# A change to a kernel

A Trainium2 kernel in raw Bass. Each change is traced through the code before it is run; then its result is given, and at the end why.

## The inputs

From the reference program:

~~~python
D_MODEL = 1024
BATCH = 1
SEQ = 512
DEPTH = 2
GRID_W = 64
CTX_LEN = 256
NORM_EPS = 1e-6
HEAD_DIM = D_MODEL // 16
GLA_HEADS = 4
GLA_DV = HEAD_DIM
GLA_DK = HEAD_DIM // 2
GLA_GATE_RANK = 16
GLA_TAU = 16.0
GLA_CHUNK = 64
NAT_HEADS = 4
NAT_DH = HEAD_DIM
NAT_WIN_R = 8
NAT_WIN_C = 16
DIFF_HEADS = 4
DIFF_DH = HEAD_DIM
Q_BLOCK = 128
ROPE_BASE = 10000.0
PEER_HEADS = 8
PEER_NKEYS = 128
PEER_EXPERTS = PEER_NKEYS * PEER_NKEYS
PEER_QDIM = 128
PEER_HALF = PEER_QDIM // 2
PEER_TOPK = 16
PEER_TOKEN_BLOCK = 128
GLA_WIDTH = GLA_HEADS * GLA_DV
NAT_WIDTH = NAT_HEADS * NAT_DH
DIFF_WIDTH = DIFF_HEADS * 2 * DIFF_DH
MIX_WIDTH = GLA_WIDTH + NAT_WIDTH + DIFF_WIDTH
PROJ_SIZES = (GLA_HEADS * GLA_DK, GLA_HEADS * GLA_DK, GLA_WIDTH, GLA_WIDTH, GLA_GATE_RANK, GLA_GATE_RANK,
              NAT_WIDTH, NAT_WIDTH, NAT_WIDTH, DIFF_WIDTH, DIFF_WIDTH, DIFF_WIDTH)
PROJ_WIDTH = sum(PROJ_SIZES)
kernel_name = "hybrid_gla_natten_diffattn_peer_dit"
def setup_inputs(seed: int = 0) -> dict:
    key = jax.random.key(seed)
    ks = jax.random.split(key, 21)
    D = D_MODEL
    def nrm(k, shape, s):
        return jax.random.normal(k, shape, jnp.float32) * s
    return {
        "x": nrm(ks[0], (BATCH, SEQ, D), 1.0),
        "c": nrm(ks[1], (BATCH, D), 1.0),
        "ctx": nrm(ks[2], (BATCH, CTX_LEN, D), 1.0),
        "c_ctx": nrm(ks[3], (D,), 1.0),
        "ada_w": nrm(ks[4], (DEPTH, D, 6 * D), 0.5 * D ** -0.5),
        "ada_b": nrm(ks[5], (DEPTH, 6 * D), 0.01),
        "norm1_g": 1.0 + nrm(ks[6], (DEPTH, D), 0.02),
        "norm2_g": 1.0 + nrm(ks[7], (DEPTH, D), 0.02),
        "w_in": nrm(ks[8], (DEPTH, D, PROJ_WIDTH), D ** -0.5),
        "gla_gate_up": nrm(ks[9], (DEPTH, 2, GLA_GATE_RANK, GLA_HEADS * GLA_DK), GLA_GATE_RANK ** -0.5),
        "gla_gate_b": 1.0 + nrm(ks[10], (DEPTH, 2, GLA_HEADS * GLA_DK), 0.1),
        "gla_norm_g": 1.0 + nrm(ks[11], (DEPTH, GLA_WIDTH), 0.02),
        "nat_rpb": nrm(ks[12], (DEPTH, NAT_HEADS, 2 * NAT_WIN_R - 1, 2 * NAT_WIN_C - 1), 0.1),
        "diff_lambda": nrm(ks[13], (DEPTH, 4, DIFF_DH), 0.1),
        "diff_norm_g": 1.0 + nrm(ks[14], (DEPTH, DIFF_WIDTH), 0.02),
        "w_out": nrm(ks[15], (DEPTH, MIX_WIDTH, D), MIX_WIDTH ** -0.5),
        "peer_wq": nrm(ks[16], (DEPTH, D, PEER_HEADS * PEER_QDIM), D ** -0.5),
        "peer_subkeys": nrm(ks[17], (DEPTH, 2, PEER_NKEYS, PEER_HALF), PEER_HALF ** -0.5),
        "peer_u": nrm(ks[18], (DEPTH, PEER_EXPERTS, D), D ** -0.5),
        "peer_v": nrm(ks[19], (DEPTH, PEER_EXPERTS, D), PEER_HEADS ** -0.5),
        "final_g": 1.0 + nrm(ks[20], (D,), 0.02),
    }
def setup_inputs(seed=0):
    import zlib
    import numpy as np
    out = dict(_drawn_inputs(seed))
    spreads = {}
    factors = {'ada_b': 3.184,
     'norm1_g': 5.821,
     'norm2_g': 15.387,
     'gla_gate_b': 5.074,
     'gla_norm_g': 8.0,
     'nat_rpb': 8.0,
     'diff_lambda': 5.866,
     'diff_norm_g': 37.867,
     'final_g': 8.747}
    for name, (base, spread) in spreads.items():
        noise = np.random.default_rng([zlib.crc32(name.encode()), seed]).standard_normal(out[name].shape)
        drawn = base * np.exp(spread * noise) if base else spread * noise
        out[name] = jnp.asarray(drawn.astype(out[name].dtype))
    for name, factor in factors.items():
        out[name] = (out[name] * factor).astype(out[name].dtype)
    return out
~~~

## The kernel

This version passes the check below. Parts that the changes do not touch are left out, as marked.

~~~python
from contextlib import ExitStack
from math import exp as _exp
import numpy as np
import concourse.bass as bass
from concourse import mybir
ALU = mybir.AluOpType
ACT = mybir.ActivationFunctionType
F32 = mybir.dt.float32
U8 = mybir.dt.uint8
U32 = mybir.dt.uint32
AX_X = mybir.AxisListType.X
P = 128
D = 1024
KD = D // P
DEPTH = 2
# ... lines 16 to 37 left out
RING = 8
# ... lines 39 to 69 left out
    def sem(self, name):
        s = self.stack.enter_context(self.nc.semaphore(f"{self.name}_{name}"))
        self.sems.append(s)
        return s
# ... lines 74 to 107 left out
        self.eng, self.sem, self.count = eng, sem, 0
# ... lines 109 to 122 left out
def ada_strips(nc, m, acc, w, k):
    for strip in range(4):
        mm = nc.tensor.matmul(acc[32 * strip:32 * strip + 2], m.silu[:, :, k], w[:, 512 * strip:512 * strip + 512],
# ... lines 126 to 135 left out
def setup(nc, m, PR, HT, first_w, scratch):
    with Stage(nc, "setup") as st:
# ... lines 138 to 145 left out
        acc = st.ps("acc", [P, 512])
# ... lines 147 to 153 left out
        with nc.Block() as block:
# ... lines 155 to 168 left out
            def _(act):
# ... lines 170 to 186 left out
                for stream in range(2):
                    act.wait_ge(spreads, stream + 1)
                    nc.scalar.activation(sh[:, stream].rearrange("p (a n) -> p a n", a=2), spread[:, 0:2], ACT.Copy).then_inc(shifts, 1)
                act.wait_ge(squared, NT)
            @block.tensor
            def _(pe):
# ... lines 193 to 196 left out
                for k in range(KD):
                    pe.wait_ge(ada[k], 16)
                    ada_strips(nc, m, acc, w[:, k], k).then_inc(used, 1)
# ... lines 200 to 210 left out
            def _(dve):
# ... lines 212 to 221 left out
                for strip in range(4):
                    row = rows[32 * strip:32 * strip + 2]
                    nc.vector.tensor_tensor(row, row, acc[32 * strip:32 * strip + 2], ALU.add).then_inc(added, 1)
# ... lines 225 to 231 left out
def norm_modulate(nc, m, l, gain, which, t0, t1, HT, st, block, ht, rows_of, H=None, after=None, ready=False):
    sc, sh, g, junk = rows_of[:, 0:2], rows_of[:, 2:4], rows_of[:, 4], rows_of[:, 5]
    stat = st.sb("stat", [P, 4, NT])
    own = H is None
    h = st.sb("h", [P, 2, D]) if own else H
    tr = st.ps("htr", [P, 2, 2, 512])
    rows, ssq, mean, root, inv = (st.sem(x) for x in ("mod_rows", "ssq", "mean", "root", "inv"))
    coef, hs, hb, trs, shifts = (st.sem(x) for x in ("coef", "hscaled", "h", "htr", "shifts"))
    ev0, ev1 = ht
    tiles = list(range(t0, t1))
# ... lines 242 to 253 left out
    def _(act):
# ... lines 255 to 260 left out
        for i, t in enumerate(tiles):
            act.wait_ge(trs, i + 1)
            nc.scalar.activation(HT[:, 0:4, t * P:(t + 1) * P], tr[:, i % 2, 0].rearrange("p (k n) -> p k n", n=P),
                                 ACT.Copy).then_inc(ev0, 1)
    @block.vector
    def _(dve):
# ... lines 267 to 280 left out
        def evacuate(i):
            t = tiles[i]
            dve.wait_ge(trs, i + 1)
            nc.vector.tensor_copy(HT[:, 4:8, t * P:(t + 1) * P],
                                  tr[:, i % 2, 1].rearrange("p (k n) -> p k n", n=P)).then_inc(ev1, 1)
        for i, t in enumerate(tiles):
            if own and i >= 2:
                dve.wait_ge(trs, i - 1)
            nc.vector.scalar_tensor_tensor(out=h[:, i % 2 if own else t], in0=m.X[:, t], scalar=stat[:, 3, t:t + 1],
                                           in1=sc[:, 0 if t < CT else 1], op0=ALU.mult, op1=ALU.mult).then_inc(hs, 1)
# ... lines 291 to 294 left out
    def _(pool):
        if not ready:
            pool.wait_ge(shifts, 16 * len(streams))
        for i, t in enumerate(tiles):
            pool.wait_ge(hs, i + 1)
# ... lines 300 to 302 left out
    def _(pe):
        for i, t in enumerate(tiles):
            pe.wait_ge(hb, i + 1)
            if i >= 2:
                pe.wait_ge(ev0, i - 1)
                pe.wait_ge(ev1, i - 1)
# ... lines 309 to 314 left out
def project(nc, m, l, HT, PR, w, scratch):
    last = l == DEPTH - 1
    first = l == 0
    WR, BANKS, AR = PROJ_RING, 3, 2
# ... lines 319 to 322 left out
    with Stage(nc, f"proj{l}") as st:
        acc = st.ps("acc", [P, BANKS, 512])
# ... lines 325 to 337 left out
        with nc.Block() as block:
            def product(pe, i):
# ... lines 340 to 351 left out
                for k in range(KD):
                    mm = nc.tensor.matmul(acc[:, i % BANKS, 0:wd], HT[:, k, t * P:(t + 1) * P], w[:, c % WR, k, 0:wd],
# ... lines 354 to 423 left out
            def _(dve):
                for i, (c, t) in enumerate(work):
                    c0, wd, _ = chunks[c]
                    dve.wait_ge(prods, i + 1)
                    nc.vector.tensor_copy(PR[:, t, c0:c0 + wd], acc[:, i % BANKS, 0:wd]).then_inc(ev, 1)
# ... lines 429 to 441 left out
def build(nc, a, out, stop=None, keep=None):
# ... lines 443 to 450 left out
    with ExitStack() as ctx:
# ... lines 452 to 466 left out
        m.ug = [ctx.enter_context(nc.semaphore(f"u_rows{i}")) for i in range(RING)]
        m.vg = [ctx.enter_context(nc.semaphore(f"v_rows{i}")) for i in range(RING)]
# ... lines 469 to 513 left out
def gla_gates(nc, m, l, PR, QT, KT, B, QW, S, orders):
    with Stage(nc, f"gates{l}") as st:
# ... lines 516 to 520 left out
        U = st.sb("U", [P, 2, 256])
        tr = st.ps("tr", [P, 2, 512])
        Z = st.ps("Z", [P, 2, 1024])
        acc = st.ps("acc", [P, 2, 512])
# ... lines 525 to 530 left out
        with nc.Block() as block:
# ... lines 532 to 536 left out
            def _(pe):
                pe.wait_ge(small, 32)
                nc.tensor.transpose(acc[:, 0, 0:2], brow[:], m.small[0:2, 0:2]).then_inc(btr, 1)
# ... lines 540 to 562 left out
                for i, (d, n) in enumerate(steps):
# ... lines 564 to 569 left out
                    nc.tensor.matmul(acc[:, i % 2, 0:256], KN[:, d, t], PR[:, t, GV:GV + 256],
                                     start=True, stop=True).then_inc(upd, 1)
            @block.scalar
            def _(act):
                for t in range(NT):
                    act.wait_ge(trs, t + 1)
                    act.wait_ge(evg, t + 1)
                    nc.scalar.activation(KT[:, t * P:(t + 1) * P], tr[:, t % 2, P:2 * P], ACT.Copy).then_inc(evk, 1)
# ... lines 578 to 593 left out
                for i, (d, n) in enumerate(steps):
                    act.wait_ge(ktr, i + 1)
                    nc.scalar.activation(KN[:, d, orders[d][n]], tr[:, i % 2, 0:P], ACT.Copy).then_inc(kn, 1)
            @block.vector
            def _(dve):
# ... lines 599 to 603 left out
                nc.vector.tensor_copy(bcol[:], acc[:, 0, 0:2]).then_inc(bready, 1)
# ... lines 605 to 632 left out
                for i, (d, n) in enumerate(steps):
                    t = orders[d][n]
                    dve.wait_ge(upd, i + 1)
                    nc.vector.tensor_tensor(U[:, d], acc[:, i % 2, 0:256], m.block, ALU.mult).then_inc(us, 1)
                    dve.wait_ge(us, i + 1)
                    link(nc.vector.scalar_tensor_tensor(out=S[:, d, n + 1], in0=S[:, d, n], scalar=tot[:, d, t:t + 1],
                                                        in1=U[:, d], op0=ALU.mult, op1=ALU.add))
def level_half(ap, s, half):
    return ap.rearrange("p (n a s) -> p n a s", a=2, s=s)[:, :, half]
def gla_scores(nc, m, l, t0, PR, Y, QT, KT, B, QW, S, orders):
    tiles = [(d, t) for d in range(2) for t in range(t0, NT)]
    n_dir = NT - t0
    BANKS = 6
    OPERANDS_AT, EVACUATE_AT = 1, 3
    with Stage(nc, f"glascore{l}") as st:
# ... lines 648 to 656 left out
        masked, zeroed, subs, absd, decays, khat, qf, qexp, scs, cps, outs, ev0, ev1, chain = (st.sem(x) for x in (
            "masks", "zeroed", "subs", "absd", "decays", "khat", "qf", "qexp", "scores", "copies", "outs", "ev0", "ev1", "chain"))
        head_rows = [slice(32 * h, 32 * h + 32) for h in range(HEADS)]
        with nc.Block() as block:
# ... lines 661 to 667 left out
            def _(act):
# ... lines 669 to 674 left out
                def expand(n):
# ... lines 676 to 680 left out
                    for h, rows in enumerate(head_rows):
                        nc.scalar.activation(Q[rows, n % 2, NLEV - 1, h], QT[rows, t * P:(t + 1) * P], ACT.Copy)
                    act.wait_ge(qf, n + 1)
                    for h, rows in enumerate(head_rows):
                        ins = nc.scalar.activation(Q[rows, n % 2, 0:NLEV - 1, h], QF[rows], ACT.Copy)
# ... lines 686 to 689 left out
                for n in range(len(tiles)):
# ... lines 691 to 694 left out
                    if 0 < n <= n_dir:
                        act.wait_ge(outs, n)
                        nc.scalar.activation(Y[:, tiles[n - 1][1], 0:256], O[:, (n - 1) % 2, 0:256], ACT.Copy).then_inc(ev0, 1)
# ... lines 698 to 707 left out
            def _(pe):
                def output(n):
                    d, t = tiles[n]
                    pe.wait_ge(cps, NLEV * (n + 1))
                    if n >= 2:
                        pe.wait_ge(*((ev0, n - 1) if n - 2 < n_dir else (ev1, n - 1 - n_dir)))
# ... lines 714 to 736 left out
            def _(dve):
# ... lines 738 to 754 left out
                def evacuate(n):
                    d, t = tiles[n]
                    if d == 1:
                        dve.wait_ge(outs, n + 1)
                        if n == n_dir:
                            dve.wait_ge(ev0, n_dir)
                        nc.vector.tensor_tensor(Y[:, t, 0:256], Y[:, t, 0:256], O[:, n % 2, 0:256], ALU.add).then_inc(ev1, 1)
# ... lines 762 to 802 left out
def attention(nc, m, l, PR, Y, kind):
# ... lines 804 to 816 left out
    with Stage(nc, f"{kind}{l}") as st:
# ... lines 818 to 847 left out
        with nc.Block() as block:
# ... lines 849 to 934 left out
            def _(act):
                for t in range(NT):
# ... lines 937 to 940 left out
                    for half in range(2):
                        rows = slice(64 * half, 64 * half + 64)
                        ins = nc.scalar.activation(QT[rows, :, half, t * P:(t + 1) * P],
                                                   S[rows, t % 2, 0:CQ * P].rearrange("p (c n) -> p c n", n=P),
                                                   ACT.Copy, scale=64 ** -0.5)
# ... lines 946 to 966 left out
                def final(u):
# ... lines 968 to 970 left out
                    nc.scalar.activation(Y[:, t, y0 + h * dv:y0 + (h + 1) * dv], O[:, u % 2, 0:dv], ACT.Copy, scale=factor)
# ... lines 972 to 976 left out
                for u in range(N):
# ... lines 978 to 983 left out
                    nc.scalar.activation(AT[:, u % 2, 0:n], tr[:, 0, 0:n], ACT.Copy).then_inc(eva, 1)
# ... lines 985 to 1163 left out
            at = link.mark(nc.vector.tensor_tensor(s.hot[:], stretch(s.partf[:, half, heads].rearrange("p (n o) -> p n o", o=1), TOPK),
                                                   bcast(s.iota, 1, HH * TOPK), ALU.is_equal))
            yield
            link.hold(at)
            hot = s.hot[:].rearrange("p (h k) j -> p h k j", h=HH)
            at = link.mark(nc.vector.tensor_tensor(hot, hot, bcast(s.idxf[:, half, a:a + HH], 2, TOPK), ALU.mult))
            yield
            link.hold(at)
            at = link.mark(nc.vector.tensor_reduce(s.sel[:, half, heads], s.hot[:], AX_X, ALU.add))
            yield
        link.hold(at)
        at = link.mark(nc.vector.scalar_tensor_tensor(out=s.sel[:, 2, heads], in0=s.sel[:, 0, heads], scalar=float(NKEYS),
                                                      in1=s.sel[:, 1, heads], op0=ALU.mult, op1=ALU.add))
        yield
        link.hold(at)
        at = link.mark(nc.vector.tensor_scalar(s.chosen[:, place, heads], s.sel[:, 2, heads], float(l * EXPERTS), None, ALU.add))
        yield
        link.hold(at)
        nc.vector.tensor_copy(s.expert[:, place, heads], s.chosen[:, place, heads]).then_inc(sems.chosen, 1)
    dve.wait_ge(sems.soft, j + 1)
    soft = s.soft[:].rearrange("p (h k) -> p h k", k=TOPK)
    at = link.mark(nc.vector.tensor_reduce(s.sums[:, 0], soft, AX_X, ALU.add))
    yield
    link.hold(at)
    at = link.mark(nc.vector.reciprocal(s.sums[:, 1], s.sums[:, 0]))
    yield
    link.hold(at)
    nc.vector.tensor_tensor(s.gate[:, place].rearrange("p (h k) -> p h k", k=TOPK), soft,
                            stretch(s.sums[:, 1].rearrange("p (h o) -> p h o", o=1), TOPK), ALU.mult).then_inc(sems.gated, 1)
def retrieve(nc, dve, link, s, sems, ps, l, j, place):
    for h in range(PH):
        yield from search(nc, dve, link, s, sems, ps, PH * j + h)
    yield from select(nc, dve, link, s, sems, l, j, place)
def softmax_exp(nc, act, s, sems, j):
    act.wait_ge(sems.shifted, j + 1)
    nc.scalar.activation(s.soft[:], s.soft[:], ACT.Exp).then_inc(sems.soft, 1)
def search_sems(st):
    sems = Model()
    sems.queries, sems.keyed, sems.searched, sems.shifted, sems.soft, sems.chosen, sems.gated, sems.chain = (
        st.sem(x) for x in ("queries", "keyed", "searched", "shifted", "soft", "chosen", "gated", "chain"))
    return sems
def experts(nc, m, l, t0, Y, out):
    tiles = list(range(NT - HIDDEN, NT)) + list(range(CT, NT - HIDDEN)) + list(range(t0, CT))
    T = len(tiles)
    n_heads = T * HEADS
    rstat = m.rstat
    GROUPS, GROUP = 32, 4
    RGROUPS = RING // GROUP
    u_rows, v_rows = (m.a[n].rearrange("l e d -> (l e) d") for n in ("peer_u", "peer_v"))
    more = l + 1 < DEPTH
    CW = 256
    CHUNKS = 6 * D // CW
    MOD_AT, MOD_ADD = [4, 10, 16, 22], [56, 104]
# ... lines 1217 to 1223 stand in the diff
    LENT = ALONE // (2 * RING)
    SIDE_STEP, HELD = 6, 6
    SCORES_AT = {0: 0, 20: 1}
    U_ALL, V_ALL = T * SLOTS, T * SLOTS
    TAIL = V_ALL - SLOTS - LAG
    streams = [0, 1] if t0 < CT else [0]
    norm_streams = [0, 1] if t0 < CT else [1]
    with Stage(nc, f"experts{l}") as st:
        s = Model()
        s.U, s.V = st.sb("U", [P, RING, D]), st.sb("V", [P, RING, D])
        w_out, wq = s.U, s.V
        s.H = Y
        s.QT = st.sb("QT", [P, NT, PH, P])
        rows = s.QT[:, 1:NT].rearrange("p t h n -> p t (h n)")
        n_s = len(norm_streams)
        g, sc, sh = rows[:, 0], rows[:, 1:1 + n_s], rows[:, 1 + n_s:1 + 2 * n_s]
        lent = st.sb("lent", [P, KD * TOK])
        HT = lent[:].rearrange("p (k n) -> p k n", n=TOK)
        s.spread, s.part_out = lent[:, 0:P * 32], lent[:, P * 32:P * 32 + D]
        s.G = st.sb("G", [P, 2, D])
        gate_row = s.G
        turn_out = st.sb("YT", [P, 2, KD, P])
        s.ada = turn_out[:].rearrange("p a k n -> p (a k n)").rearrange("p (k c) -> p k c", c=CW)
        s.rows = st.sb("adarows", [2, 2 * CW])
        half_out = st.sb("half", [P, 2, 512])
        gain, s.sub = st.sb("gain", [P, 512]), st.sb("sub", [P, NKEYS])
        stat = st.sb("stat", [P, 3, NT])
        s.val, s.idx = st.sb("val", [P, 2, PH, TOPK]), st.sb("idx", [P, 2, PH, TOPK], U32)
        s.top, s.pos = st.sb("top", [P, PH, TOPK]), st.sb("pos", [P, PH, TOPK], U32)
        s.rest, s.cand = st.sb("rest", [P, 2, NKEYS]), st.sb("cand", [P, 256])
        sub_rows = s.cand[:, 0:NKEYS].rearrange("n (s d) -> n s d", s=2)
        s.idxf, s.part, s.partf = st.sb("idxf", [P, 2, PH, TOPK]), st.sb("part", [P, 2, SLOTS], U32), st.sb("partf", [P, 2, SLOTS])
        s.hot, s.sel = st.sb("hot", [P, SLOTS // 2, TOPK]), st.sb("sel", [P, 3, SLOTS])
        s.soft, s.sums = st.sb("soft", [P, SLOTS]), st.sb("sums", [P, 2, PH])
        s.chosen, s.expert, s.gate = st.sb("chosen", [P, 2, SLOTS]), st.sb("expert", [P, 2, SLOTS], U32), st.sb("gate", [P, 2, SLOTS])
        s.turned = st.sb("turned", [P, 2, P], U32)
        s.dots, s.gelu, s.w = st.sb("dots", [P, 2, SLOTS]), st.sb("gelu", [P, SLOTS]), st.sb("w", [P, SLOTS])
        s.iota = m.iota
        acc = st.ps("acc", [P, 2, 2, 512])
        ps = st.ps("keys", [P, 2, 512])
        tr = st.ps("tr", [P, 512])
        mod = st.ps("mod", [P, 512])
        out_acc, turn = acc[:, 0], acc[:, 1]
        sems = search_sems(st)
        ug, vg = m.ug, m.vg
        st.gathers = ug + vg
        gains, w_in, gate_in, key_in, wq_in, coef_in, shift_in = (st.sem(x) for x in (
            "gains", "wout", "gatein", "keyin", "wq", "coefin", "shiftin"))
        w_in2, wq_in2 = st.sem("wout2"), st.sem("wq2")
        means, roots, normed, coefs, ytrs, turns, ev0, ev1, prods, scaled1, added1 = (st.sem(x) for x in (
            "means", "roots", "normed", "coefs", "subtr", "turns", "ev0", "ev1", "prods", "resid", "xadded"))
        squared, mean, root, hs, qprods, qev, subbed = (st.sem(x) for x in (
            "squared", "mean", "root", "h", "qprods", "qev", "subbed"))
        dots, gelus, weights, sums, scaled, zeroed, gates = (st.sem(x) for x in (
            "dots", "gelus", "weights", "vsums", "scaled", "zeroed", "gates"))
        xdone, next_rows, next_shift, next_coef, next_sq, next_mean, next_root, next_hs = (st.sem(x) for x in (
            "xdone", "nextrows", "nextshift", "nextcoef", "nextsq", "nextmean", "nextroot", "nexth"))
# ... lines 1281 to 1286 stand in the diff
            order += [("y", i), ("h", i - 1)]
        order += [("h", T - 1)]
        place = {what: n for n, what in enumerate(order)}
        between = {0: [], 1: [("y", 2)], 2: [("h", 1), ("y", 3)]}
        for i in range(3, T):
            between[i] = [("h", i - 1)] + ([("y", i + 1)] if i + 1 < T else [])
        next_w = s.QT[:, 0:4].rearrange("p (b t) h n -> p b (t h n)", b=2).rearrange("p b (k n) -> p b k n", k=KD)
        next_sc, next_sh = (s.QT[:, x].rearrange("p h n -> p (h n)") for x in (4, 5))
        next_g = lent[:, P * 32 + D:P * 32 + 2 * D]
        next_h = Y[:, 0]
        next_HT = Y[:, NT - HIDDEN:NT].rearrange("p t d -> p (t d)").rearrange("p (k n) -> p k n", k=KD)
        next_out = half_out[:].rearrange("p a (b n) -> p (a b) n", b=2)
        WIDTHS = [240] * 12 + [PROJ - 12 * 240]
        ROWS_AT = 4 * (T - 1)
        units = [(c, i) for c in range(2) for i in range(HIDDEN - 1)] + [(c, HIDDEN - 1) for c in range(2)]
        units += [(c, i) for c in range(2, len(WIDTHS)) for i in range(HIDDEN)]
        EARLY_UNITS = 2 * (HIDDEN - 1)
        last_unit = {c: max(u for u, x in enumerate(units) if x[0] == c) for c in range(len(WIDTHS))}
        UNITS_AT = [11, 11, 12, 12, 13, 13] + [g for g in range(15, 32) for _ in range(2)]
        BEFORE = len(UNITS_AT)
        TAIL_UNITS_AT = [2 + 2 * n for n in range(len(units) - BEFORE)]
        TURN_AT = [8, 9, 11, 14]
# ... lines 1309 to 1314 stand in the diff
            return [tr[:], mod[:]] if i == 0 else [acc[:, 0, 0], acc[:, 0, 1]]
        def token(k):
            return 32 * (k % GROUP) + k // GROUP
        def u_count(n):
            return 16 * (n // RING + 1 + (LENT if n >= SLOTS else 0))
        def in_u_ring(v):
            return v < ALONE and v // RING % 2 == 1 or v >= TAIL and (v - TAIL) // RING % 2 == 1
        def v_slot(v):
            b = v % RING
            if v < ALONE:
                turn, ring_of = v // (2 * RING) + 1, s.U if in_u_ring(v) else s.V
                return (ring_of[:, b], ug[b], 16 * (SLOTS // RING + turn)) if in_u_ring(v) else (ring_of[:, b], vg[b], 16 * turn)
            if v < TAIL:
                return s.V[:, b], vg[b], 16 * (v // RING - LENT + 1)
            q = (v - TAIL) // (2 * RING) + 1
            if in_u_ring(v):
                return s.U[:, b], ug[b], 16 * (U_ALL // RING + LENT + q)
            return s.V[:, b], vg[b], 16 * (TAIL // RING - LENT + q)
        with nc.Block() as block:
            @block.gpsimd
            def _(pool):
                pool.wait_ge(prods, 2 * T)
                def ask_u(j, k):
                    n = j * SLOTS + k
                    if k in (0, SLOTS // 2):
                        pool.wait_ge(sems.chosen, 2 * j + 1 + 2 * k // SLOTS)
                    if SLOTS <= n < SLOTS + RING:
                        pool.wait_ge(sums, (ALONE - 2 * RING + k) // GROUP + 1)
                    elif n >= RING:
                        pool.wait_ge(dots, n - RING + 1)
                    pool.indirect_dma_start(s.U[:, n % RING], None, u_rows, bass.IndirectOffsetOnAxis(
                        ap=s.expert[:, j % 2, k:k + 1], axis=0)).then_inc(ug[n % RING], 16)
                def ask_v(v):
                    i, e = v // SLOTS, token(v % SLOTS)
                    if v == 0:
                        pool.wait_ge(qprods, 2 * T)
                    if v % SLOTS == 0:
                        pool.wait_ge(turned, i + 1)
                    if v % GROUP == 0:
                        if RING <= v < 2 * RING:
                            pool.wait_ge(dots, SLOTS - RING + v % RING + GROUP)
                        elif TAIL + RING <= v < TAIL + 2 * RING:
                            pool.wait_ge(dots, U_ALL - RING + v % RING + GROUP)
                        elif 2 * RING <= v < ALONE or v >= TAIL + 2 * RING:
                            pool.wait_ge(sums, v // GROUP - 2 * RGROUPS + 1)
                        elif v >= ALONE:
                            pool.wait_ge(sums, v // GROUP - RGROUPS + 1)
                    into, done, _ = v_slot(v)
                    pool.indirect_dma_start(into, None, v_rows, bass.IndirectOffsetOnAxis(
                        ap=s.turned[:, i % 2, e:e + 1], axis=0)).then_inc(done, 16)
                for j in range(T):
                    for k in range(SLOTS):
                        ask_u(j, k)
# ... lines 1368 to 1371 left out
                        elif j >= 2 and (j - 1) * SLOTS + k - LAG >= SLOTS + RING:
                            ask_v((j - 1) * SLOTS + k - LAG)
                    if j == 0:
                        for v in range(RING, ALONE):
# ... lines 1376 to 1378 left out
                for v in range(V_ALL - 2 * RING, V_ALL):
# ... lines 1380 to 1382 left out
            def _(sp):
# ... lines 1384 to 1391 left out
                for x, stream in enumerate(norm_streams):
                    sp.dma_start(sc[:, x], row_bcast(mod_row(m, l, 1 - stream, 4))).then_inc(coef_in, 16)
                for x, stream in enumerate(norm_streams):
                    sp.dma_start(sh[:, x], row_bcast(mod_row(m, l, 1 - stream, 3))).then_inc(shift_in, 16)
                for half, sem in ((0, wq_in), (1, wq_in2)):
                    cols = slice(512 * half, 512 * half + 512)
                    sp.dma_start(wq[:, :, cols], m.a["peer_wq"][l].rearrange("(k p) n -> p k n", p=P)[:, :, cols]).then_inc(sem, 16)
                sp.wait_ge(scaled1, 2 * T)
                for stream in streams:
                    sp.dma_start(s.G[:, stream], row_bcast(mod_row(m, l, stream, 5))).then_inc(gates, 16)
                if not more:
                    sp.wait_ge(qprods, 2 * T)
                    sp.dma_start(final_g, row_bcast(m.a["final_g"])).then_inc(final_in, 16)
                    for i, t in enumerate(tiles):
                        sp.wait_ge(next_hs, i + 1)
                        sp.dma_start(out[0, (t - CT) * P:(t - CT + 1) * P], Y[:, t]).then_inc(final_out, 16)
                    sp.wait_ge(final_out, 16 * T)
                if more:
                    sp.wait_ge(prods, 2 * T)
                    w, b = m.ada_w[l + 1].rearrange("(k p) n -> p k n", p=P), m.ada_b[l + 1:l + 2]
                    for i in range(CHUNKS):
                        if i:
                            sp.wait_ge(modded, i)
                        sp.dma_start(s.ada, w[:, :, i * CW:(i + 1) * CW]).then_inc(adas, 16)
                        if i % 2 == 0:
                            if i:
                                sp.wait_ge(stored, 16 * (i // 2))
                            if i == ROWS_AT:
                                sp.wait_ge(sems.searched, PH * T)
                                sp.dma_start(next_g, row_bcast(m.a["norm1_g"][l + 1])).then_inc(next_rows, 16)
                                sp.dma_start(next_sc, row_bcast(mod_row(m, l + 1, 0, 1))).then_inc(next_rows, 16)
                                sp.dma_start(next_sh, row_bcast(mod_row(m, l + 1, 0, 0))).then_inc(next_shift, 16)
                            for row in range(2):
                                sp.dma_start(s.rows[row:row + 1], b[:, i * CW:(i + 2) * CW]).then_inc(rows_in, 16)
                        else:
                            sp.wait_ge(added, i // 2 + 1)
                            sp.dma_start(m.mods[l + 1][:, (i - 1) * CW:(i + 1) * CW], s.rows[:]).then_inc(stored, 16)
                    sp.wait_ge(stored, 16 * (CHUNKS // 2))
                sp.wait_ge(gates, 16 * len(streams))
            @block.scalar
            def _(act):
                def evacuate(kind, i):
                    act.wait_ge(turns, place[kind, i] + 1)
                    nc.scalar.activation(turned_into(kind, i)[:, 0:4], turn[:, 0].rearrange("p (k n) -> p k n", n=P),
                                         ACT.Copy).then_inc(ev0, 1)
                def square(i):
                    act.wait_ge(added1, 2 * i + 2)
                    nc.scalar.activation(Y[:, tiles[i]], m.X[:, tiles[i]], ACT.Square, accum_out=stat[:, 0, i:i + 1]).then_inc(squared, 1)
                def square_root(i):
                    act.wait_ge(mean, i + 1)
                    nc.scalar.activation(stat[:, 2, i:i + 1], stat[:, 1, i:i + 1], ACT.Sqrt).then_inc(root, 1)
                def queries(i):
                    for b, bank in enumerate(query_banks(i)):
# ... lines 1445 to 1450 stand in the diff
                evacuate("y", 1)
                square(0)
                square_root(0)
                evacuate("h", 0)
                queries(0)
                for i in range(1, T):
                    for what in between[i]:
                        evacuate(*what)
# ... lines 1459 to 1464 stand in the diff
                    queries(i)
                def load_chunk(c):
                    cols = slice(240 * c, 240 * c + WIDTHS[c])
                    act.dma_start(next_w[:, c % 2, :, 0:WIDTHS[c]], m.w_in[l + 1].rearrange("(k p) n -> p k n", p=P)[
                        :, :, cols]).then_inc(next_win[c % 2], 16)
                def next_square(i):
                    act.wait_ge(xdone, i + 1)
                    if i:
                        act.wait_ge(next_sq, i)
                    nc.scalar.activation(half_out[:].rearrange("p a n -> p (a n)"), m.X[:, tiles[i]], ACT.Square,
                                         accum_out=stat[:, 0, i:i + 1]).then_inc(next_sq, 1)
                def next_norm(i):
                    act.wait_ge(next_mean, i + 1)
                    nc.scalar.activation(stat[:, 2, i:i + 1], stat[:, 1, i:i + 1], ACT.Sqrt).then_inc(next_root, 1)
                    act.wait_ge(next_turns, i + 1)
                    for half in range(2):
                        nc.scalar.activation(next_HT[:, 4 * half:4 * half + 4, i * P:(i + 1) * P],
                                             ps[:, half].rearrange("p (k n) -> p k n", n=P), ACT.Copy).then_inc(next_ht, 1)
                def next_unit(u):
                    c, i = units[u]
                    act.wait_ge(next_prods, u + 1)
                    if u >= 4:
                        act.wait_ge(next_stored[u % 4], 16 * (u // 4))
                    else:
                        act.wait_ge(next_sq, HIDDEN)
                    nc.scalar.activation(next_out[:, u % 4, 0:WIDTHS[c]], ps[:, u % 2, 0:WIDTHS[c]], ACT.Copy).then_inc(next_ev, 1)
                    act.wait_ge(next_ev, u + 1)
                    act.dma_start(m.pr[i * P:(i + 1) * P, 240 * c:240 * c + WIDTHS[c]],
                                  next_out[:, u % 4, 0:WIDTHS[c]]).then_inc(next_stored[u % 4], 16)
                    if u == last_unit[c] and c + 2 < len(WIDTHS):
                        load_chunk(c + 2)
                zero = m.iota[:, 0:1]
                nc.scalar.activation(s.spread, stretch(zero, P * 32), ACT.Copy).then_inc(zeroed, 1)
# ... lines 1498 to 1503 stand in the diff
                        act.wait_ge(wtr, j)
                        act.wait_ge(zeroed, 1)
                        act.wait_ge(sums, GROUPS * (j - 1))
                        for c in range(GROUP):
# ... lines 1508 to 1513 stand in the diff
                            act.wait_ge(next_mean, i + 1)
                            nc.scalar.activation(stat[:, 2, i:i + 1], stat[:, 1, i:i + 1], ACT.Sqrt).then_inc(next_root, 1)
                    if j == 1:
                        softmax_exp(nc, act, s, sems, 1)
                    if 0 < j < T - 1:
                        softmax_exp(nc, act, s, sems, j + 1)
                    if more and j == T - 1:
                        act.wait_ge(sems.searched, PH * T)
                        load_chunk(0)
                        load_chunk(1)
                        for i in range(HIDDEN - 1):
                            next_square(i)
                        next_norm(0)
                        next_norm(1)
                        next_square(HIDDEN - 1)
                        for i in range(2, HIDDEN - 1):
                            next_norm(i)
                        for u in range(BEFORE):
                            if u == EARLY_UNITS:
                                next_norm(HIDDEN - 1)
                            next_unit(u)
                    if more and j == T:
                        for u in range(BEFORE, len(units)):
                            next_unit(u)
                        for b in range(4):
                            act.wait_ge(next_stored[b], 16 * ((len(units) - b + 3) // 4))
            @block.tensor
            def _(pe):
                def transposes(kind, i):
                    n = place[kind, i]
                    if n:
                        pe.wait_ge(ev0, n)
                        pe.wait_ge(ev1, n)
                    if kind == "h":
                        pe.wait_ge(hs, i + 1)
                    for k in range(KD):
                        if kind == "y" and k == KD // 2:
                            pe.wait_ge(normed, i + 1)
                        mm = nc.tensor.transpose(turn[:, k // 4, (k % 4) * P:(k % 4 + 1) * P],
                                                 Y[:, tiles[i], k * P:(k + 1) * P], m.ident)
                    mm.then_inc(turns, 1)
                def project_out(i, half):
                    n = place["y", i]
                    pe.wait_ge(ev0, n + 1)
                    pe.wait_ge(ev1, n + 1)
                    if i == 0:
                        pe.wait_ge(w_in if half == 0 else w_in2, 16)
                    else:
                        pe.wait_ge(scaled1, 2 * i - 1 + half)
                    for k in range(KD):
                        mm = nc.tensor.matmul(out_acc[:, half], turn_out[:, i % 2, k], w_out[:, k, half * 512:(half + 1) * 512],
                                              start=k == 0, stop=k == KD - 1)
                    mm.then_inc(prods, 1)
                def queries(i, banks=(0, 1)):
                    n = place["h", i]
                    pe.wait_ge(ev0, n + 1)
                    pe.wait_ge(ev1, n + 1)
# ... lines 1571 to 1645 left out
                def beside(j, g):
# ... lines 1647 to 1652 left out
                    if more and g in MOD_AT:
# ... lines 1654 to 1666 left out
                    if more and j == T - 1:
# ... lines 1668 to 1679 left out
                def weighted_sum(i, g):
                    if g == 0:
                        pe.wait_ge(spread, i + 1)
                        if i >= 2:
                            pe.wait_ge(scaled, i - 1)
# ... lines 1685 to 1688 left out
                    for half in range(2):
                        for c in range(GROUP):
                            e = 32 * c + g
                            mm = nc.tensor.matmul(acc[32 * c:32 * c + 32, i % 2, half], s.spread[:, e * 32:e * 32 + 32],
# ... lines 1693 to 1706 left out
                for j in range(2, T + 1):
                    for g in range(GROUPS if j < T else GROUPS + behind):
# ... lines 1709 to 1712 left out
                        elif more and g in TAIL_UNITS_AT:
# ... lines 1714 to 1718 left out
            def _(dve):
# ... lines 1720 to 1728 left out
                def evacuate(kind, i):
                    dve.wait_ge(turns, place[kind, i] + 1)
                    nc.vector.tensor_copy(turned_into(kind, i)[:, 4:8], turn[:, 1].rearrange("p (k n) -> p k n", n=P)).then_inc(ev1, 1)
# ... lines 1732 to 1740 left out
                def normalise(i):
# ... lines 1742 to 1750 left out
                    nc.vector.tensor_tensor(Y[:, t], Y[:, t], sh[:, x], ALU.add).then_inc(hs, 1)
# ... lines 1752 to 1793 left out
                    pass
                def add_out(j):
                    dve.wait_ge(sums, GROUPS * (j + 1))
                    if j == 0:
                        dve.wait_ge(gates, 16 * len(streams))
                    if j:
                        dve.wait_ge(xdone, j)
                    stream = 1 if tiles[j] < CT else 0
                    nc.vector.tensor_tensor(s.part_out, acc[:, j % 2].rearrange("p a b -> p (a b)"), s.G[:, stream],
                                            ALU.mult).then_inc(scaled, 1)
                    yield
                    dve.wait_ge(scaled, j + 1)
                    nc.vector.tensor_tensor(m.X[:, tiles[j]], m.X[:, tiles[j]], s.part_out, ALU.add).then_inc(xdone, 1)
                def weigh(j):
                    dve.wait_ge(gelus, j + 1)
                    dve.wait_ge(sems.gated, j + 1)
                    if j:
                        dve.wait_ge(wtr, j)
                    nc.vector.tensor_tensor(s.w[:], s.gate[:, j % 2], s.gelu[:], ALU.mult).then_inc(weights, 1)
                def next_norm(k):
                    if k == COEF_AT:
                        dve.wait_ge(next_rows, 32)
                        nc.vector.scalar_tensor_tensor(out=next_sc, in0=next_sc, scalar=1.0, in1=next_g,
                                                       op0=ALU.add, op1=ALU.mult).then_inc(next_coef, 1)
                    elif k in MEAN_AT:
                        i = MEAN_AT.index(k)
                        dve.wait_ge(next_sq, i + 1)
                        nc.vector.tensor_scalar(stat[:, 1, i:i + 1], stat[:, 0, i:i + 1], 1.0 / D, EPS, ALU.mult, ALU.add).then_inc(next_mean, 1)
                    elif k in SHIFT_AT:
                        i = SHIFT_AT.index(k)
                        dve.wait_ge(next_root, i + 1)
                        if i:
                            dve.wait_ge(next_turns, i)
                        else:
                            dve.wait_ge(next_coef, 1)
                            dve.wait_ge(next_shift, 16)
                        link(nc.vector.reciprocal(stat[:, 1, i:i + 1], stat[:, 2, i:i + 1]))
                        link(nc.vector.scalar_tensor_tensor(out=next_h, in0=m.X[:, tiles[i]], scalar=stat[:, 1, i:i + 1], in1=next_sc,
                                                            op0=ALU.mult, op1=ALU.mult))
                        nc.vector.tensor_tensor(next_h, next_h, next_sh, ALU.add).then_inc(next_hs, 1)
                def close(i, part):
                    if part == 0:
                        dve.wait_ge(next_sq, i + 1)
                        nc.vector.tensor_scalar(stat[:, 1, i:i + 1], stat[:, 0, i:i + 1], 1.0 / D, EPS, ALU.mult, ALU.add).then_inc(next_mean, 1)
                    else:
                        dve.wait_ge(next_root, i + 1)
                        link(nc.vector.reciprocal(stat[:, 1, i:i + 1], stat[:, 2, i:i + 1]))
                        dve.wait_ge(final_in, 16)
                        nc.vector.scalar_tensor_tensor(out=Y[:, tiles[i]], in0=m.X[:, tiles[i]], scalar=stat[:, 1, i:i + 1], in1=final_g,
                                                       op0=ALU.mult, op1=ALU.mult).then_inc(next_hs, 1)
                for j in range(T):
                    finding = retrieve(nc, dve, link, s, sems, ps, l, j + 1, (j + 1) % 2) if j + 1 < T else iter(())
                    adding = add_out(j - 2) if j >= 2 else iter(())
# ... lines 1847 to 1853 stand in the diff
                            weigh(j - 1)
                        if k in (OUT_AT, OUT_AT + 2):
                            next(adding, None)
                        elif k == TURNED_AT:
                            dve.wait_ge(etr, j + 1)
                            nc.vector.tensor_copy(s.turned[:, j % 2], tr[:, 0:P]).then_inc(turned, 1)
                        elif k >= SIDE_AT and (j or (k - SIDE_AT) % SIDE_STEP == 0):
                            next(finding, None)
                        if more and j == T - 1:
                            next_norm(k)
                        if not more and j >= 2 and k in CLOSE_AT:
                            close(j - 2, CLOSE_AT.index(k))
                        if more and k in MOD_ADD:
                            i = 2 * j + MOD_ADD.index(k)
                            dve.wait_ge(modded, 2 * (i + 1))
                            dve.wait_ge(rows_in, 32 * (i + 1))
                            nc.vector.tensor_tensor(s.rows[:], s.rows[:], mod[0:2], ALU.add).then_inc(added, 1)
                    if j == 0:
                        for _ in range(HELD):
                            next(finding, None)
                        weigh(0)
                        for _ in finding:
                            pass
                weigh(T - 1)
                for j in (T - 2, T - 1):
                    for _ in add_out(j):
                        pass
                    if not more:
                        close(j, 0)
                        close(j, 1)
def kernel(**inputs):
    import numpy as _np
    import concourse.bacc as _bacc
    from concourse import mybir as _mybir
    from concourse.bass_utils import run_bass_kernel_spmd as _run
    nc = _bacc.Bacc("TRN2", target_bir_lowering=False, num_devices=1)
    arrays, args = {}, {}
    for name, a in list(inputs.items()) + list(shape_constants().items()):
        a = _np.ascontiguousarray(a)
        arrays[f"in_{name}_dram"] = a
        args[name] = nc.dram_tensor(f"in_{name}_dram", a.shape, _mybir.dt.from_np(a.dtype), kind="ExternalInput").ap()
    out = nc.dram_tensor("out_dram", (1, SEQ, D), F32, kind="ExternalOutput").ap()
    build(nc, args, out)
    r = _run(nc, [arrays], core_ids=[0])
    return r.results[0]["out_dram"]
~~~

## The check

Each version is built for the chip and then run in the instruction-level simulator with its race detector on. The run must end, and the outputs must be finite and agree with the reference within bounds. A version can fail by a data race, a semaphore race, a deadlock, NaN or inf, wrong values, a read of memory that it has not written, or a refusal by the build. The simulator fills memory that was never written with NaN and refuses most reads of bytes that still belong to an earlier tile.

## Change 1, to the kernel above

~~~diff
--- before.py
+++ after.py
@@ -1217,7 +1217,8 @@
     STEP_AT, SIDE_AT = [0, 4, 8, 12], 8
     QUERIES_AT = [1, 5, 9, 13]
     EXPERTS_AT, WEIGHTS_AT, WTR_AT = 9, 2, 1
-    OUT_AT, TURNED_AT = 28, 48
+    OUT_AT, TURNED_AT, HELD_AT = 28, 48, 40
+    HELD_STEPS = T - 1 if more else T
     AHEAD_AT = {0: [76 + 4 * n for n in range(RING)], 1: [96 + 4 * n for n in range(RING)]}
     LEAD, LAG = RING // 2, RING
     ALONE = 5 * RING
@@ -1281,6 +1282,7 @@
         next_turns, next_ht, next_prods, next_ev = (st.sem(x) for x in ("nextturns", "nextht", "nextprods", "nextev"))
         next_win, next_stored = [st.sem(f"nextw{b}") for b in range(2)], [st.sem(f"nextst{b}") for b in range(4)]
         etr, wtr, turned, spread = (st.sem(x) for x in ("etr", "wtr", "turned", "spread"))
+        held_h = st.sem("heldh")
         adas, rows_in, modded, added, stored = (st.sem(x) for x in ("adas", "rowsin", "modded", "added", "stored"))
         order = [("y", 0), ("y", 1), ("h", 0), ("y", 2), ("h", 1), ("y", 3), ("h", 2)]
         for i in range(4, T):
@@ -1309,6 +1311,8 @@
         MEAN_AT, SHIFT_AT, COEF_AT = [24, 30, 36, 46], [27, 33, 39, 49], 6
         CLOSE_AT = [OUT_AT + 12, OUT_AT + 16]
         final_g, final_in, final_out = next_g, st.sem("finalin"), st.sem("finalout")
+        def h_bank(j):
+            return acc[:, 1 if j < 2 else j % 2].rearrange("p a b -> p (a b)")
         def turned_into(kind, i):
             return turn_out[:, i % 2] if kind == "y" else HT[:, :, tiles[i] * P:(tiles[i] + 1) * P]
         def query_banks(i):
@@ -1445,6 +1449,8 @@
                         act.wait_ge(qprods, 2 * i + b + 1)
                         nc.scalar.activation(s.QT[:, i, 4 * b:4 * b + 4], bank.rearrange("p (h n) -> p h n", n=P),
                                              ACT.Copy).then_inc(qev, 1)
+                def hold_h(j):
+                    nc.scalar.activation(h_bank(j), s.H[:, tiles[j]], ACT.Copy).then_inc(held_h, 1)
                 act.wait_ge(means, 1)
                 nc.scalar.activation(rstat[:, 2, 0:n_heads], rstat[:, 1, 0:n_heads], ACT.Sqrt).then_inc(roots, 1)
                 evacuate("y", 0)
@@ -1459,6 +1465,10 @@
                     square(i)
                     square_root(i)
                 evacuate("h", T - 1)
+                act.wait_ge(ev0, len(order))
+                act.wait_ge(ev1, len(order))
+                act.wait_ge(hs, 1)
+                hold_h(0)
                 softmax_exp(nc, act, s, sems, 0)
                 act.wait_ge(hs, T)
                 for i in range(1, T):
@@ -1498,6 +1508,8 @@
                 for j in range(T + 1):
                     if j:
                         act.wait_ge(dots, SLOTS * j)
+                        if j == 1:
+                            hold_h(1)
                         if j > 1:
                             act.wait_ge(weights, j - 1)
                         nc.scalar.activation(s.gelu[:], s.dots[:, (j - 1) % 2], ACT.Gelu_apprx_tanh).then_inc(gelus, 1)
@@ -1508,6 +1520,9 @@
                             into = bass.AP(s.spread.tensor, s.spread.offset + c * 32 * 32, [[KD * TOK, P], [33, 32]])
                             ins = nc.scalar.activation(into, tr[:, P + 32 * c:P + 32 * c + 32], ACT.Copy)
                         ins.then_inc(spread, 1)
+                        if 2 <= j < HELD_STEPS:
+                            act.wait_ge(scaled, j - 1)
+                            hold_h(j)
                     for i in [j - 2] if 2 <= j < T else [T - 2, T - 1] if j == T else []:
                         if not more:
                             next_square(i)
@@ -1847,7 +1862,10 @@
                     for k in range(SLOTS):
                         n = j * SLOTS + k
                         dve.wait_ge(ug[n % RING], u_count(n))
-                        nc.vector.tensor_tensor_reduce(out=s.U[:, n % RING], in0=s.U[:, n % RING], in1=s.H[:, tiles[j]],
+                        if j < HELD_STEPS and k == (0 if j < 2 else HELD_AT):
+                            dve.wait_ge(held_h, j + 1)
+                        h = h_bank(j) if j < 2 or HELD_AT <= k and j < HELD_STEPS else s.H[:, tiles[j]]
+                        nc.vector.tensor_tensor_reduce(out=s.U[:, n % RING], in0=s.U[:, n % RING], in1=h,
                                                        scale=1.0, scalar=0.0, op0=ALU.mult, op1=ALU.add,
                                                        accum_out=s.dots[:, j % 2, k:k + 1]).then_inc(dots, 1)
                         if j >= 2 and k == WEIGHTS_AT:
~~~

### Trace

1. The hunks, in order.
 - Hunk 1 adds `HELD_AT = 40` and `HELD_STEPS`. With `more`, T is 6 and HELD_STEPS 5. In the last layer T is 4 and HELD_STEPS 4.
 - Hunk 2 adds semaphore `held_h`.
 - Hunk 3 adds `h_bank(j)`: `acc[:, 1]` for j = 0 and 1, otherwise `acc[:, j % 2]`, which is two PSUM banks seen as [P, 1024].
 - Hunk 4 adds `hold_h(j)`, an ACT Copy from `s.H[:, tiles[j]]` into `h_bank(j)`.
 - Hunk 5 issues `hold_h(0)` after the last evacuation, behind waits on ev0, ev1 and hs.
 - Hunk 6 issues `hold_h(1)` after dots 128.
 - Hunk 7 issues `hold_h(j)` for 2 <= j < HELD_STEPS after `scaled >= j - 1`.
 - Hunk 8 makes the DVE dot read `h` from PSUM once held_h has been waited for.

2. Operands. The ACT write is fp32 from SBUF to PSUM, 1024 elements. The Trainium skill lists ScalarE as able to write 4-byte types to PSUM, with a 4K free-dimension limit. The reduce takes `s.U` from SBUF and one tensor from PSUM. Only a second PSUM tensor input would be read as zeros, so this is legal. Shapes are [P, 1024] on both inputs. `add_out` already reads the same two-bank view. `h_bank` and `HELD_STEPS` are defined in the enclosing scope before the blocks use them. One more semaphore is small growth.

3. hold_h(0): is `acc[:, 1]` still the transpose buffer? `turn = acc[:, 1]` is written by PE transposes and read by ACT (`turn[:, 0]`) and DVE (`turn[:, 1]`). Each evacuation increments ev0 or ev1 once, and `order` has 2T entries: 12, or 8 in the last layer. Waiting for both at `len(order)` means every transpose was written and every half read. The later `queries(i)` use `acc[:, 0, 0]` and `acc[:, 0, 1]`, which are other banks, and tile 0 uses `tr` and `mod`. The source, Y tile `tiles[0]`, is completed by the add that increments hs, and `hs >= 1` covers it. The earlier `square(0)` junk write to that tile comes before the normalisation.

4. Can hunk 5 deadlock? ACT now needs DVE's evacuation of ("h", T-1) before it runs `softmax_exp(0)`. If DVE ran the whole of retrieve(0), with its `wait_ge(sems.soft, 1)`, before that evacuation, the two would wait on each other. The DVE lines that order these (1752 to 1793) are left out. No printed line shows that order. This stays an open, unproven risk. Beyond it, DVE must already have completed hs T for this transpose to exist.

5. DVE at j = 0, k = 0 waits held_h >= 1, which hold_h(0) gives before ACT's softmax. All 128 dots read `acc[:, 1]`. ACT at j = 1 waits `dots >= 128` and then overwrites the same banks with tile 1, so no read of tile 0 is outstanding. `hs >= T` was waited earlier, so Y of tile 1 is ready. DVE at j = 1, k = 0 waits held_h >= 2. DVE's tail after j = 0 needs gelus 1 and then soft 2, and both come after hold_h(1), which needs only dots 128. No cycle.

6. PE beside the j = 1 reads. `weighted_sum(0)` writes `acc[..., 0, half]`, a different pair of banks. `weighted_sum(1)` writes `acc[..., 1, half]` and has no scaled wait, since i < 2. Does it overwrite the held row too early? Its g = 0 waits `spread >= 2`, and ACT increments that only after `dots >= 256`, when every tile-1 dot has finished. That closes it, and shows why tile 1 is held in side 1.

7. Middle trip, j = 2, held in `acc[:, 0]`. ACT has waited dots 256, wtr 2 and `sums >= 32`, so weighted_sum(0) has finished its writes. It then waits `scaled >= 1`, which add_out(0) increments on reading `acc[:, 0]` at DVE k = 28. Only then is the bank written. DVE reads k = 0..39 from Y, and at k = 40 waits held_h >= 3. `weighted_sum(2)` waits spread 3, which implies dots 384. Meanwhile PE writes side 1 for tile 1. No bank has two users.

8. j = 3 holds in `acc[:, 1]`: sums 64, scaled 2. j = 4 (with `more`) holds in `acc[:, 0]`: sums 96, scaled 3. The next weighted sum into each side waits spread j + 1, after that tile's 128 dots. At j = 5, and in `T - 1` generally with `more`, HELD_STEPS excludes the hold and the expression falls back to Y. The held_h counts are 1 through HELD_STEPS, and each wait is j + 1, all raised by one engine in order.

9. Could the new ACT wait on scaled deadlock with the search? ACT issues `softmax_exp(j + 1)` after hold_h(j), and hold_h(j) needs DVE to reach k = 28. `finding` starts at `SIDE_AT = 8`, one step per k, so about twenty steps run first. These belong to `search`. The soft wait lies in `select`, after all eight searches. The body of search is left out, but twenty steps would have to cover eight heads and the selection. Eight searches with top 16 from two halves and a 256-wide candidate list take far more. Between k = 28 and k = 40, DVE only needs xdone, which is its own, and the gathers. Pool's waits there are on earlier dots, and on sums of groups that need spread j, incremented before hold_h(j) in ACT's queue.

10. PE against DVE at k = 40: hold_h(j) also stands behind `wtr >= j` and `sums >= 32(j-1)`. The weights for wtr are made at k = 2. DVE's add_out at k = 28 already waits on that same sums value. TURNED_AT 48 comes later and adds no earlier need.

11. Last layer, `close(j-2)` at k = 40 and 44. DVE first waits held_h j + 1 and then next_sq. ACT's `next_square(j-2)` follows hold_h(j) and needs only xdone, from k = 30. `close` overwrites Y of `tiles[j-2]`, whose hold was confirmed two tiles before. With four tiles the last trip j = 3 behaves alike.

12. First layer, `next_h = Y[:, 0]` is `tiles[4]`, written by DVE at j = 5, k = 27. hold_h(4) read it, and DVE waited held_h >= 5 at j = 4, k = 40. `next_HT` covers Y tiles 2 to 5, that is `tiles[0..3]`, written by ACT at j = 5. All dots of those tiles ended before `dots >= 640`, and their holds had completed before DVE used them. Y is not overwritten under a reader.

13. Values. The Copy moves fp32 to fp32, so dots are unchanged. Accumulation in acc after an ACT write: VectorE and ScalarE writes do not alter has_written bits, so what matters is the start flag of weighted_sum's first matmul. That line is left out. Side 0 was already dirty from projections and side 1 from transposes, so an earlier dependence on zero contents cannot have worked without a start or a zeroing. A zeroing between the sides' uses would lie in the unseen 1685 to 1688, but that is PE code, and PE writes only by matmul, after the spread wait.

14. Weighing. Every printed new access has a closing wait. The riskiest is hold_h(j) into the side that add_out drains, closed by `act.wait_ge(scaled, j - 1)` and, towards the next matmul, by the spread wait. The only remaining doubt is the unseen DVE order around evacuate("h", T-1) in step 4, which could only give a deadlock. The forecast is a pass.

Verdict before the run: it passes the check (chance of passing: 83 in 100).

### Result

The version passed the check. It also gave the right result on a Trainium2 chip.

## Why change 1 passed

A near version deadlocked:

~~~text
DeadlockException: Deadlock detected!
simulate(): machine quiescent with 13 timeline(s) still parked — deadlock:
  Core 0: DVE waits for ACT, ACT waits for DVE.
  Core 0: DVE is stuck at I-18023 (TensorScalarPtr, kernel.py:1834): experts0_nextsq (Sem151) is 0 and must be >= 1. ACT I-10737 (Activation, kernel.py:1483) would add 1, but comes 3 instructions after I-10732, where ACT is stuck; 3 more instructions would add to it.
  Core 0: ACT is stuck at I-10732 (Activation, kernel.py:1452): experts0_scaled (Sem158) is 3 and must be >= 4. DVE I-18042 (TensorTensor, kernel.py:1815) would add 1, but comes 14 instructions after I-18023, where DVE is stuck; 2 more instructions would add to
~~~

From that version to this one:

~~~diff
--- before.py
+++ after.py
@@ -1219,4 +1219,5 @@
     EXPERTS_AT, WEIGHTS_AT, WTR_AT = 9, 2, 1
     OUT_AT, TURNED_AT, HELD_AT = 28, 48, 40
+    HELD_STEPS = T - 1 if more else T
     AHEAD_AT = {0: [76 + 4 * n for n in range(RING)], 1: [96 + 4 * n for n in range(RING)]}
     LEAD, LAG = RING // 2, RING
@@ -1508,4 +1509,6 @@
                     if j:
                         act.wait_ge(dots, SLOTS * j)
+                        if j == 1:
+                            hold_h(1)
                         if j > 1:
                             act.wait_ge(weights, j - 1)
@@ -1518,7 +1521,6 @@
                             ins = nc.scalar.activation(into, tr[:, P + 32 * c:P + 32 * c + 32], ACT.Copy)
                         ins.then_inc(spread, 1)
-                        if j < T:
-                            if j >= 2:
-                                act.wait_ge(scaled, j - 1)
+                        if 2 <= j < HELD_STEPS:
+                            act.wait_ge(scaled, j - 1)
                             hold_h(j)
                     for i in [j - 2] if 2 <= j < T else [T - 2, T - 1] if j == T else []:
@@ -1861,7 +1863,7 @@
                         n = j * SLOTS + k
                         dve.wait_ge(ug[n % RING], u_count(n))
-                        if k == (0 if j < 2 else HELD_AT):
+                        if j < HELD_STEPS and k == (0 if j < 2 else HELD_AT):
                             dve.wait_ge(held_h, j + 1)
-                        h = h_bank(j) if j < 2 or k >= HELD_AT else s.H[:, tiles[j]]
+                        h = h_bank(j) if j < 2 or HELD_AT <= k and j < HELD_STEPS else s.H[:, tiles[j]]
                         nc.vector.tensor_tensor_reduce(out=s.U[:, n % RING], in0=s.U[:, n % RING], in1=h,
                                                        scale=1.0, scalar=0.0, op0=ALU.mult, op1=ALU.add,
~~~

The easiest place to break is the trip j = T - 1 of the layer with `more`, where ACT and DVE need each other. There DVE runs `next_norm(k)`, and at k = 24, the first entry of `MEAN_AT`, it waits `next_sq >= 1`. Only at k = `OUT_AT` = 28 does it reach `add_out(3)`, whose multiply raises `scaled` to 4. ACT issues `next_square(0)` after the hold's place in the same trip. A hold there would first wait `scaled >= 5 - 1`.

The near version held every j < T. Its message shows exactly this cycle in `experts0`: DVE at I-18023 with nextsq 0, needing 1; ACT at I-10732 with scaled 3, needing 4, three instructions before the square I-10737.

`HELD_STEPS = T - 1 if more else T`, with `if 2 <= j < HELD_STEPS`, drops hold and wait at j = 5, and DVE's `held_h` wait and choice of `h` use the same bound, so it reads `s.H`. The last layer may hold at j = 3, because DVE runs no `next_norm` there: `scaled >= 2` comes at k = 28, and `close` asks for `next_sq` only at k = 40.

Elsewhere the `scaled` wait protects the drained side, and the `spread` wait keeps the next weighted sum off it. The deciding rule, that each engine meets its waits in queue order, comes from the code and the message.

The trace in hindsight. The pass was reached without its main reason. Step 8 noted that j = 5 falls back to Y, but no step asked what a hold there would do; step 9 set the `scaled` wait against the search steps before k = 28 and the waits up to k = 40, step 10 against `wtr` and `sums`, and neither named the `next_sq` wait at k = 24.

Step 9, "DVE only needs xdone": at k = 30 DVE also waits `scaled`, which is its own, and `finding` also advances at k = 29 and at k = 31 to 39 for j + 1 < T, with the waits of `search` left out. Step 11, "needs only xdone": `next_square(1)` also waits `next_sq >= 1`, already raised by ACT itself. Step 14, "The only remaining doubt": steps 9 and 13 also rested on left-out lines.

Steps 4, 9 and 13 leaned on unseen code; the pass settles those doubts for the simulator, and the chip run gave the right result.

To carry over. When a copy with a wait on another engine's progress is added to every trip of a loop, compare that wait with the other engine's own waits in each special trip, above all the last, where extra work such as `next_norm` may ask for something queued behind the copy.
